# A change to a kernel

A Trainium2 kernel in raw Bass. Each change is traced through the code before it is run; then its result is given, and at the end why.

## The inputs

From the reference program:

~~~python
D_MODEL = 1024
BATCH = 1
SEQ = 1024
DEPTH = 2
CONV_WIDTH = D_MODEL // 2
CONV_HEADS = 8
CONV_K = 3
POOL_WIDTH = D_MODEL // 2
POOL_WINDOWS = (2, 4, 8, 16)
POOL_GROUPS = len(POOL_WINDOWS)
POOL_GROUP_DIM = POOL_WIDTH // POOL_GROUPS
MIX_WIDTH = CONV_WIDTH + POOL_WIDTH
IN_COLS = 4 * CONV_WIDTH + 2 * POOL_WIDTH
NORM_EPS = 1e-6
DEPTH_2 = 1
CHUNK = 64
Q_BLOCK = 128
GMLP_BLOCK = 128
A_GROUPS = 4
A_GDIM = 64
A_WIDTH = A_GROUPS * A_GDIM
B_HEADS = 4
B_QK_DIM = 64
B_V_DIM = 2 * B_QK_DIM
B_WIDTH = B_HEADS * B_V_DIM
C_HEADS = 4
C_HEAD_DIM = 64
C_WIDTH = C_HEADS * C_HEAD_DIM
IDX_HEADS = 8
IDX_DIM = 32
TOPK_MAX = 256
MIX_WIDTH_2 = A_WIDTH + B_WIDTH + C_WIDTH
FFN_HIDDEN = -(-8 * D_MODEL // (3 * 256)) * 256
OFF_A_U = 0
OFF_A_V = OFF_A_U + A_WIDTH
OFF_B_Q = OFF_A_V + A_WIDTH
OFF_B_K = OFF_B_Q + B_HEADS * 2 * B_QK_DIM
OFF_B_V = OFF_B_K + B_HEADS * 2 * B_QK_DIM
OFF_C_Q = OFF_B_V + B_WIDTH
OFF_C_K = OFF_C_Q + C_WIDTH
OFF_C_V = OFF_C_K + C_WIDTH
def setup_inputs(seed=0):
    out = dict(first_inputs(seed))
    for name, value in second_inputs(seed + 1).items():
        if name != "x":
            out[name + "_2"] = value
    return out
def setup_inputs(seed=0):
    import zlib
    import numpy as np
    out = dict(_drawn_inputs(seed))
    spreads = {}
    factors = {'gmlp_b_s_2': 3.404,
     'gmlp_ln_g_2': 7.49,
     'gmlp_ln_b_2': 37.571,
     'lam_q1_2': 4.993,
     'lam_k1_2': 3.666,
     'lam_k2_2': 3.278,
     'diff_subln_g_2': 5.303,
     'ln1_b_2': 2.675,
     'ln2_b_2': 2.84}
    for name, (base, spread) in spreads.items():
        noise = np.random.default_rng([zlib.crc32(name.encode()), seed]).standard_normal(out[name].shape)
        drawn = base * np.exp(spread * noise) if base else spread * noise
        out[name] = jnp.asarray(drawn.astype(out[name].dtype))
    for name, factor in factors.items():
        out[name] = (out[name] * factor).astype(out[name].dtype)
    return out
~~~

## The kernel

This version passes the check below. Parts that the changes do not touch are left out, as marked.

~~~python
import math
from contextlib import ExitStack, contextmanager
import concourse.bass as bass
from concourse import mybir
FP32 = mybir.dt.float32
FP32R = mybir.dt.float32r
INT32 = mybir.dt.int32
BF16 = mybir.dt.bfloat16
ALU = mybir.AluOpType
ACT = mybir.ActivationFunctionType
AX = mybir.AxisListType
P = 128
D = 1024
T = 1024
KT = D // P
# ... lines 16 to 20 left out
TAPS = 3
WINDOWS = (2, 4, 8, 16)
PAD = 8
RMS_EPS = 1e-6
P1_ROLES = 6
SPLIT = 4
# ... lines 27 to 71 left out
N_UNITS = 14
# ... lines 73 to 76 left out
UNIT_COLS = [P * n for n in range(2)] + [OFF_B_Q + P * n for n in range(8)] + [OFF_C_Q + P * n for n in range(4)]
# ... lines 78 to 94 left out
    def __init__(self, eng, sem, start=0):
        self.eng, self.sem, self.n, self.off = eng, sem, start, 0
# ... lines 97 to 116 left out
def build(nc, x, c, w_ada, b_ada, g_pre, w_in, w_conv, w_pool, pool_scale, w_out, g_post,
# ... lines 118 to 127 left out
    with ExitStack() as ctx:
        def sb(name, shape, dt=FP32):
            return ctx.enter_context(nc.sbuf_tensor(name, shape, dt))
        def sem(name):
            return ctx.enter_context(nc.semaphore(name))
# ... lines 133 to 135 left out
        act_region = sb("act_region", [P, 2 * KT, T])
        prob = [[act_region[:, r + m, :] for m in range(2)] for r in (2, 4, KT + 2)]
        probT = [act_region[:, KT + 4 + n, :] for n in range(2)]
        identity = sb("identity", [P, P])
        ones = sb("ones", [P, P])
# ... lines 141 to 144 left out
        c_col = sb("c_col", [P, KT])
# ... lines 146 to 162 left out
        with over() as t:
# ... lines 164 to 166 left out
            cu = t("cu", [P, TAPS - 1 + T])
            conv = t("conv", [P, T])
            gate_buf = t("gate_buf", [P, T])
            p_buf = t("p_buf", [P, PAD + T])
            win_a = t("win_a", [P, PAD + T])
            win_b = t("win_b", [P, PAD + T])
# ... lines 173 to 219 left out
        lam = sb("lam", [P, 2])
# ... lines 221 to 226 left out
        low_mask, high_mask = sb("low_mask", [P, 1], INT32), sb("high_mask", [P, 1], INT32)
        flag = sb("flag", [P, N_TS], INT32)
        cnt, need, sign, thr_s = (sb(n, [P, N_TS]) for n in ("cnt", "need", "sign", "thr_s"))
        neg_max = sb("neg_max", [P, 3, 2, 2])
        q_scale = sb("q_scale", [P, 2])
        o_ss = sb("o_ss", [P, TT, BH])
        den = sb("den", [P, N_ITEMS, 2])
        o_den = win_fix[:, 0:2, :].rearrange("p a (t h) -> p (a t) h", h=BH)
        c_den = sb("c_den", [P, CH])
        den_r = sb("den_r", [P, 2])
        rstd_col = sb("rstd_col", [P, TT])
        table = sb("table", [P, 1])
        sqs = [sq, sq_odd]
        sqs2 = [sq2, silu_buf]
# ... lines 241 to 249 stand in the diff
        x_tile = [sem(f"x_tile{t}") for t in range(TT)]
        scale_loaded = [sem(f"scale_loaded{t}") for t in range(KT)]
# ... lines 252 to 257 stand in the diff
        s_hi, s_lo = sem("s_hi"), sem("s_lo")
        t_ready = sem("t_ready")
        u_copied, c_used, b_used, gate_done, p_copied, gp_done = (
            sem(n) for n in ("u_copied", "c_used", "b_used", "gate_done", "p_copied", "gp_done"))
        y_conv, pooled, mixed, y_pool, wpool_ready = (
            sem(n) for n in ("y_conv", "pooled", "mixed", "y_pool", "wpool_ready"))
        o_copied, sq_ready, sq_added = sem("o_copied"), sem("sq_ready"), sem("sq_added")
        xsq_ready, p_half, gp_half = sem("xsq_ready"), sem("p_half"), sem("gp_half")
        diag_ready, rstd_spread = sem("diag_ready"), sem("rstd_spread")
        diag2_ready, rstd2_spread = sem("diag2_ready"), sem("rstd2_spread")
        late_loaded = [sem(f"late_loaded{n}") for n in range(2)]
        late_used, late_col, late_taken = sem("late_used"), sem("late_col"), sem("late_taken")
        x_even, x_odd, y_scaled = sem("x_even"), sem("x_odd"), sem("y_scaled")
        stat_done, var_ready, rstd_ready = sem("stat_done"), sem("var_ready"), sem("rstd_ready")
# ... lines 272 to 281 left out
        ROW_PSCALE = ROW_CONV + LAYERS * TAPS * CB
# ... lines 283 to 292 left out
        U_GROUP = [U_FFN + sum(2 * n + KT for n in GROUPS[:g]) + (SPLIT if g else 0) for g in range(len(GROUPS))]
# ... lines 294 to 327 left out
        def half(a):
            return slice(a * HALF, (a + 1) * HALF)
        def x_square(k):
            return (u_buf, conv, gate_buf, cu[:, TAPS - 1:])[k // 2][:, half(k % 2)]
        def tiles(a):
            return slice(a * TT // 2, (a + 1) * TT // 2)
        def staged(t):
            return act_region[:, t, :]
        def late_square(k):
            return (f_buf[:, half(0)], f_buf[:, half(1)], rstd2_diag[:, half(0)])[k - ON_DVE]
        def out_stat(t, c_):
            return o_ss[:, t, c_:c_ + 1]
        SUM_1, SUM_2, NEG_MEAN, RSTD = range(4)
        g_row, b_row = sq2, sum2
# ... lines 342 to 348 stand in the diff
            for t in range(TT):
                sp.dma_start(yT[:, t, :], x[0, t * P:(t + 1) * P, :]).then_inc(x_tile[t], 16)
            for t in range(KT):
                sp.dma_start(act_region[:, t, :], w_ada_v[0, :, t, D:2 * D]).then_inc(scale_loaded[t], 16)
            def load(u, slot, src):
                sp.wait_ge(hi_ready, 1 + u)
                sp.wait_ge(lo_ready, 1 + u)
                sp.dma_start(w_raw[slot][:], src).then_inc(raw_loaded[slot], 16)
            def load_in(l, u, slot, j, r):
                load(u, slot, w_in_v[l, :, :, bass.ds(ROLE_AT[r] + j * P, P)])
            def load_out(l, n):
                load(l * UL + P1_UNITS + n, n % 2, w_out_v[l, :, :, n % KT * P:(n % KT + 1) * P])
            for l in range(LAYERS):
                for q in range(P1_LOOP):
                    if l == 0 and q == 1:
                        for t in range(KT):
                            sp.wait_ge(x_tile[t], 16)
                            sp.dma_start(act_region[:, KT + t, :], w_ada_v[0, :, t, 0:D]).then_inc(shift_loaded[t], 16)
# ... lines 367 to 369 left out
                with loop(sp, CB - 1) as j:
                    for q, r in enumerate(ROLE_ORDER):
# ... lines 372 to 389 left out
            def unit_load(n):
# ... lines 391 to 396 left out
                src = w_in_2v[:, :, UNIT_COLS[n]:UNIT_COLS[n] + P] if n < N_UNITS else \
                    w_out_2v[:, :, (n - N_UNITS) % KT * P:((n - N_UNITS) % KT + 1) * P]
                sp.dma_start(w_raw[u % 2][:], src).then_inc(raw_loaded[u % 2], 16)
# ... lines 400 to 430 left out
            for g, n in enumerate(GROUPS):
                ug = U_GROUP[g]
                first = 0
                if g == 0:
                    for q in range(2 * SPLIT):
                        load(ug + q, (ug + q) % 2, w_gu(q % SPLIT // 2, q % 2))
                    ug, first = ug + SPLIT, SPLIT // 2
                with loop(sp, n - first) as j:
                    for r in range(2):
                        load(ug + 2 * (j + first) + r, (ug + r) % 2, w_gu(F_AT[g] + j + first, r))
# ... lines 441 to 463 left out
        def _(pool):
# ... lines 465 to 469 left out
            pool.sem_inc(id_ready, 1)
            own.did(g.memset(ones[:], 1.0))
            own.did(g.memset(cu[:, 0:TAPS - 1], 0.0))
            for b in (p_buf, win_a, win_b):
                own.did(g.memset(b[:, 0:PAD], 0.0))
# ... lines 475 to 477 left out
            for i, w in enumerate(WINDOWS):
# ... lines 479 to 481 left out
            for i, w in enumerate(WINDOWS):
# ... lines 483 to 488 left out
            pool.sem_inc(const_ready, 1)
            pool.wait_ge(rstd_spread, 2)
            pool.wait_ge(shift_loaded[KT - 1], 32)
# ... lines 492 to 564 left out
            for n, t in enumerate(ON_POOL):
# ... lines 566 to 570 left out
        def _(act):
            own = Tally(act, act_own)
            act.dma_start(c_col[:], c.rearrange("b (p t) -> (b p) t", t=KT)).then_inc(c_loaded, 16)
# ... lines 574 to 579 left out
            for k in range(2):
                for i, a in enumerate(((ln1_g, ln1_b), (ln2_g, ln2_b))[k]):
                    act.dma_start(params2_raw[ROW2_LN[k] + i * KT:ROW2_LN[k] + (i + 1) * KT, :], rows(a))\
                       .then_inc(par_loaded, 16)
            act.dma_start(params2_raw[ROW2_SUB:N_ROWS2, :], diff_subln_g).then_inc(par_loaded, 16)
            for i, a in enumerate((lam_q1, lam_k1, lam_q2, lam_k2)):
                act.dma_start(lam_rows[:, i, :], a.broadcast_to([P, BQK])).then_inc(lam_loaded, 16)
            for s_ in (gate_done, p_copied, gp_done, g_act):
                act.sem_inc(s_, 1)
            A = nc.scalar.activation
            act.wait_ge(c_loaded, 16)
            A(c_col[:], c_col[:], ACT.Silu).then_inc(silu_c, 1)
            act.sem_inc(hi_ready, 2)
            for t in range(TT):
                act.wait_ge(x_tile[t], 16)
                A(x_junk[t], yT[:, t, :], ACT.Square, accum_out=rstd_col[:, t:t + 1]).then_inc(x_squared, 1)
            act.wait_ge(const_ready, 1)
            own.did(A(table[:], ones[:, 0:1], ACT.Sqrt))
            act.wait_ge(var_ready, 1)
            A(rstd_col[:], rstd_col[:], ACT.Sqrt).then_inc(rstd_ready, 1)
            act.wait_ge(par_ready, 1)
            A(lam[:], lam[:], ACT.Exp).then_inc(lam_exp, 1)
            def hi_at(u):
                act.wait_ge(unit_done, 1 + u)
                act.wait_ge(raw_loaded[u % 2], 16 * (u // 2 + 1))
                A(w_hi[u % 2][:], w_raw[u % 2][:], ACT.Copy).then_inc(hi_ready, 1)
            def hi_next(base, j, per, r):
                act.wait_ge(unit_done, 1 + base + per * j + r + 2)
                s_ = (base + r) % 2
                act.wait_ge(raw_loaded[s_], j * (8 * per) + 16 * ((base + r) // 2 + 2))
                A(w_hi[s_][:], w_raw[s_][:], ACT.Copy).then_inc(hi_ready, 1)
            def root(chain, a):
                act.wait_ge(var_ready, chain + 1)
                A(rstd_col[:, tiles(a)], rstd_col[:, tiles(a)], ACT.Sqrt).then_inc(rstd_ready, 1)
            def in_hi(l, a, ks):
                for k in ks:
                    act.wait_ge(t_ready, (2 * l + a) * KT + k + 1)
                    A(act_hi[:, k, half(a)], yT[:, k, half(a)], ACT.Identity, bias=mod[:, l, k:k + 1]).then_inc(s_hi, 1)
            def y_hi(l, a, ks):
                for k in ks:
# ... lines 620 to 625 left out
                    A(act_hi[:, k, half(a)], yT[:, k, half(a)], ACT.Copy).then_inc(s_hi, 1)
# ... lines 627 to 632 left out
            def x_hi(a, ks):
                for k in ks:
                    x_updated(1, a, k)
                    A(act_hi[:, k, half(a)], xT[:, k, half(a)], ACT.Copy).then_inc(s_hi, 1)
            def o_taken(l, a, d):
# ... lines 638 to 643 left out
                A(yT[:, d, half(a)], o, ACT.Copy).then_inc(o_copied, 1)
            def role(l, j, r, split=False):
                n = CB * l + j
                if r == 0:
                    act.wait_ge(c_used, 1 + n)
                    A(u_buf[:], bank[0][:], ACT.Copy).then_inc(u_copied, 1)
# ... lines 650 to 652 left out
                if r == 4:
                    act.wait_ge(mixed, 1 + n)
                    A(wpool_now, wpool_sb[:, bass.ds(CB * l + j, 1), :].rearrange("p a d -> p (a d)"),
                      ACT.Copy).then_inc(wpool_ready, 1)
                    act.wait_ge(pooled, 1 + n)
                    if split:
                        A(p_buf[:, PAD + HALF:], bank[0][:, half(1)], ACT.Copy).then_inc(p_copied, 1)
                    else:
                        A(p_buf[:, PAD:], bank[0][:], ACT.Copy).then_inc(p_copied, 1)
                if r == 5:
                    act.wait_ge(y_pool, 1 + n)
                    if split:
                        act.wait_ge(gp_half, 2 * l + 1)
                        A(gp_buf[:, half(0)], gp_buf[:, half(0)], ACT.Silu).then_inc(gp_half, 1)
                        A(gp_buf[:, half(1)], bank[1][:, half(1)], ACT.Silu).then_inc(gp_done, 1)
                    else:
                        A(gp_buf[:], bank[1][:], ACT.Silu).then_inc(gp_done, 1)
            def p_first(l):
                act.wait_ge(unit_done, 2 + l * UL + 1)
                act.wait_ge(pooled, 1 + CB * l)
                A(p_buf[:, PAD:PAD + HALF], bank[0][:, half(1)], ACT.Copy).then_inc(p_half, 1)
            def gp_first(l):
# ... lines 675 to 681 stand in the diff
            in_hi(0, 0, range(KT))
            for l in range(LAYERS):
                base, out0 = l * UL, l * UL + P1_UNITS
                for q in range(P1_ROLES):
                    hi_at(base + q + 2)
                    if q == 0:
                        p_first(l)
                    if q == 1:
                        gp_first(l)
                    if l == 0 and q in (1, 2):
                        in_hi(0, 1, range(4 * (q - 1), 4 * q))
                    if l and q == 0:
                        root(3, 1)
                    if l and q in (1, 2):
# ... lines 696 to 704 left out
                for q, r in enumerate(HALF_ORDER[1]):
                    hi_at(base + P1_ROLES + q + 2)
                    role(l, 0, r, split=True)
                with loop(act, CB - 2) as j:
                    for q, r in enumerate(ROLE_ORDER):
                        hi_next(base + P1_LOOP, j, P1_ROLES, q)
                        role(l, j + 1, r)
                for q, r in enumerate(ROLE_ORDER):
# ... lines 713 to 720 left out
                own.did(A(table[:], ones[:, 0:1], ACT.Sqrt))
# ... lines 722 to 726 left out
                for d in range(KT):
# ... lines 728 to 741 left out
                    if l and d in (4, 5):
                        act.wait_ge(vw_loaded[d - 4], 16)
                        A(vw_hi[:, 4 * (d - 4):4 * (d - 3), :], vw_raw[:, 4 * (d - 4):4 * (d - 3), :], ACT.Copy)\
                            .then_inc(vw_hi_done, 1)
            def b_leave(t):
# ... lines 747 to 749 left out
                A(bv_nat[:, t, :], bank[0][:, half(t % 2)], ACT.Copy).then_inc(vc_copied, 1)
# ... lines 751 to 757 left out
            def v_hi(g, s_):
                act.wait_ge(vw_loaded[s_], 48)
                act.wait_ge(vc_done, TT)
                A(vw_hi[:, 4 * s_:4 * s_ + 4, :], vw_raw[:, 4 * s_:4 * s_ + 4, :], ACT.Copy).then_inc(vw_hi_done, 1)
            hi_next(U_IDX, 0, 2, 0)
            A(index_tmp, bank[2][0:64, :], ACT.Copy).then_inc(ik_copied, 1)
            for g in range(4):
                A(proj[32 * g:32 * g + 32, S_IK, :], bank[2][0:32, :], ACT.Copy).then_inc(ik_copied, 1)
            hi_next(U_IDX, 0, 2, 1)
            A(proj[:, S_IQ, :], bank[0][:], ACT.Copy).then_inc(iq_copied, 1)
            act.wait_ge(unit_done, 1 + U_IDX + 2 + 2)
            A(proj[:, S_IQ + 1, :], bank[1][:], ACT.Copy).then_inc(iq_copied, 1)
            act.wait_ge(raw_loaded[U_PROJ % 2 ^ 1], 16 * ((U_PROJ + 1) // 2 + 1))
            A(w_hi[(U_PROJ + 1) % 2][:], w_raw[(U_PROJ + 1) % 2][:], ACT.Copy).then_inc(hi_ready, 1)
# ... lines 772 to 787 left out
            def unit_hi(n):
# ... lines 789 to 791 left out
                A(w_hi[u % 2][:], w_raw[u % 2][:], ACT.Copy).then_inc(hi_ready, 1)
# ... lines 793 to 805 left out
            for t in range(TT):
# ... lines 807 to 811 left out
                A(cv_nat[:, t, :], o[:, A_W:HALF], ACT.Copy).then_inc(vc_copied, 1)
                bit_signs(t)
            act.wait_ge(wsT_done, 1)
            A(wsT, bank[2][:, 0:AG * P].rearrange("p (g t) -> p g t", g=AG), ACT.Copy).then_inc(wsT_copied, 1)
# ... lines 816 to 818 left out
            A(dist_bias[:], dist_bias[:], ACT.Copy, scale=-1.0).then_inc(dist_signed, 1)
            for n in range(2, N_UNITS):
# ... lines 821 to 833 left out
                if n < 6:
                    A(proj[:, UNIT_SLOT[n], :], o, ACT.Copy, scale=BQK ** -0.5 / slope(n - 2)).then_inc(p3_copied, 1)
                elif 10 <= n < 12:
                    A(proj[:, UNIT_SLOT[n], :], o, ACT.Copy, scale=q_scale[:, n - 10:n - 9]).then_inc(p3_copied, 1)
                else:
                    A(proj[:, UNIT_SLOT[n], :], o, ACT.Copy).then_inc(p3_copied, 1)
# ... lines 840 to 850 left out
            def turned(item, k):
# ... lines 852 to 856 left out
                A(probT[g % 2][:, 0:n], bank[2][:, 0:n], ACT.Copy).then_inc(pT_copied, 1)
            exps(0)
            for b in range(2):
                for a in range(2):
                    A(act_hi[:, b, a * HALF:(a + 1) * HALF], proj[:, S_AU + b, a * HALF:(a + 1) * HALF], ACT.Copy)\
                        .then_inc(s_hi, 1)
            for k in range(N_ITEMS):
# ... lines 864 to 867 left out
                if it == BH:
# ... lines 869 to 872 left out
                    A(o_nat(i), bank[3][:, 0:HALF].rearrange("p (a c) -> p a c", a=2), ACT.Copy).then_inc(ob_taken, 1)
                if groups_of(k) == 2:
                    turned(k, 1)
                if i and it == 2:
                    act.wait_ge(cT_done, i)
                    A(act_hi[:, 6:8, (i - 1) * P:i * P], cT_bank, ACT.Copy).then_inc(c_hi, 1)
# ... lines 879 to 881 left out
            own.did(A(table[:], ones[:, 0:1], ACT.Sqrt))
# ... lines 883 to 885 left out
            A(act_hi[:, 6:8, T - P:T], cT_bank, ACT.Copy).then_inc(c_hi, 1)
# ... lines 887 to 938 left out
            def f_rounded(f, at):
                act.wait_ge(f_mul, 1 + f + 1)
                A(f_hi[:, bass.ds(at, 1), :], f_buf[:].rearrange("p (a t) -> p a t", a=1), ACT.Copy)\
# ... lines 942 to 947 left out
            for g, n in enumerate(GROUPS):
                last = g == len(GROUPS) - 1
                ug, first = U_GROUP[g], 0
                if g == 0:
                    ug, first = ug + SPLIT, SPLIT // 2
                act.wait_ge(unit_done, 1 + ug + 2 * first + 1)
                with loop(act, n - first) as j:
                    f = F_AT[g] + first + j
                    hi_next(ug + 2 * first, j, 2, 0)
                    gated(f, 0)
                    hi_next(ug + 2 * first, j, 2, 1)
                    f_rounded(f, first + j)
# ... lines 960 to 963 left out
            own.did(A(table[:], ones[:, 0:1], ACT.Sqrt))
            for d in range(KT):
                hi_at(U_LAST + d + 2)
            def out_take(t):
                act.wait_ge(outT_done, t + 1)
                A(staged(t), bank[t % 2][:], ACT.Copy, accum_out=out_stat(t, SUM_1)).then_inc(out_copied, 1)
            def out_take_first(i):
                act.wait_ge(outT_done, TT // 2 + i + 1)
                t = TT // 2 + i
                A(staged(t)[:, half(0)], bank[i][:, half(0)], ACT.Copy, accum_out=out_stat(t, SUM_1)).then_inc(out_copied, 1)
            def out_square(t):
                act.wait_ge(out_mean, t + 1)
                A(act_region[:, KT + t, :], staged(t), ACT.Square, bias=out_stat(t, NEG_MEAN), accum_out=out_stat(t, RSTD))\
# ... lines 977 to 1008 left out
        def _(dve):
            v = nc.vector
            own = Tally(dve, dve_own)
            for s_ in (c_used, y_conv, pooled, y_pool, f_mul, late_taken):
                dve.sem_inc(s_, 1)
            dve.sem_inc(lo_ready, 2)
            for t in range(TT):
                dve.wait_ge(xT_done, t + 1)
                v.tensor_copy(xT[:, :, t * P:(t + 1) * P], bank[1 + t % 2][:].rearrange("p (k c) -> p k c", c=P))\
                 .then_inc(xT_ready, 1)
            def diagonal(a):
                v.tensor_tensor(rstd_diag[:, half(a)].rearrange("p (t c) -> p t c", c=P),
                                identity[:].unsqueeze(1).broadcast_to([P, TT // 2, P]),
                                rstd_col[:, tiles(a)].unsqueeze(2).broadcast_to([P, TT // 2, P]),
                                ALU.mult).then_inc(diag_ready, 1)
# ... lines 1024 to 1033 stand in the diff
                own.did(v.tensor_scalar(r, bank[3][:, a * HALF:a * HALF + TT // 2], 1.0 / D, RMS_EPS,
                                        ALU.mult, ALU.add))
# ... lines 1036 to 1068 stand in the diff
                                    ALU.add))
            def pre(l):
                own.did(v.scalar_tensor_tensor(pre_gain[:, l], mod[:, l, KT:2 * KT], 1.0,
                                               params[:, ROW_G_PRE + l * KT:ROW_G_PRE + (l + 1) * KT],
                                               ALU.add, ALU.mult))
            def post(l):
                own.did(v.tensor_tensor(post_gain[:, l], mod[:, l, 2 * KT:3 * KT],
                                        params[:, ROW_G_POST + l * KT:ROW_G_POST + (l + 1) * KT], ALU.mult))
            pre(0)
            def late_pieces(j, ts):
                for t in ts:
                    dve.wait_ge(late_loaded[t % 2], j * (8 * KT) + 16 * (t // 2 + 1))
                    ada_add(late_sum, late_piece[t % 2][:], t, late_used)
                    dve.wait_ge(late_used, j * KT + t + 1)
            def lo_at(u):
                dve.wait_ge(hi_ready, 1 + u + 2)
                v.tensor_tensor(w_lo[u % 2][:], w_raw[u % 2][:], f32(w_hi[u % 2][:]), ALU.subtract)\
                    .then_inc(lo_ready, 1)
# ... lines 1087 to 1096 left out
            def in_lo(l, a, ks):
                for k in ks:
                    dve.wait_ge(s_hi, (4 * l + a) * KT + k + 1)
                    v.scalar_tensor_tensor(act_lo[:, k, half(a)], yT[:, k, half(a)], mod[:, l, k:k + 1],
                                           f32(act_hi[:, k, half(a)]), ALU.add, ALU.subtract).then_inc(s_lo, 1)
# ... lines 1102 to 1123 left out
            def role(l, j, r, between=None):
                n = CB * l + j
                def col(row):
                    return params[:, bass.ds(row + j, 1)]
                if r == 1:
                    dve.wait_ge(u_copied, n + 1)
                    v.tensor_tensor(cu[:, TAPS - 1:], bank[1][:], u_buf[:], ALU.mult).then_inc(c_used, 1)
                    dve.wait_ge(c_used, 1 + n + 1)
                    tap = ROW_CONV + l * TAPS * CB
                    own.did(v.tensor_scalar(conv[:], cu[:, 0:T], col(tap), None, ALU.mult))
                    for k in range(1, TAPS):
                        own.did(v.scalar_tensor_tensor(conv[:], cu[:, k:k + T], col(tap + k * CB), conv[:],
# ... lines 1136 to 1143 left out
                if r == 4:
                    dve.wait_ge(p_copied, 1 + n + 1)
                    own.did(v.tensor_tensor(win_a[:, PAD:], p_buf[:, PAD:], p_buf[:, PAD - 1:PAD - 1 + T], ALU.add))
                    src, dst = win_a, win_b
                    for k in range(len(WINDOWS) - 1):
                        s = 2 << k
                        own.did(v.scalar_tensor_tensor(dst[:, PAD:], src[:, PAD - s:PAD - s + T],
                                                       win_on[:, k, bass.ds(j, 1)], src[:, PAD:],
                                                       ALU.mult, ALU.add))
                        src, dst = dst, src
                        if between and k == 1:
                            between()
                    own.did(v.tensor_tensor(src[:, PAD:PAD + 16], src[:, PAD:PAD + 16],
                                            win_fix[:, bass.ds(j, 1), :].rearrange("p a t -> p (a t)"), ALU.mult))
                    v.scalar_tensor_tensor(win_a[:, PAD:], src[:, PAD:], win_inv[:, bass.ds(j, 1)], p_buf[:, PAD:],
                                           ALU.mult, ALU.subtract).then_inc(pooled, 1)
                    dve.wait_ge(pooled, 1 + n + 1)
                if r == 5:
                    dve.wait_ge(gp_done, 1 + n + 1)
                    dve.wait_ge(mixed, 1 + n + 1)
                    v.scalar_tensor_tensor(yT[:, bass.ds(CB + j, 1), :].rearrange("p a t -> p (a t)"), bank[2][:],
                                           col(ROW_PSCALE + l * CB), gp_buf[:], ALU.mult, ALU.mult)\
                        .then_inc(y_pool, 1)
                    if l == 0:
                        dve.wait_ge(late_col, j + 2)
                        v.tensor_tensor(mod_all[:, bass.ds((ADA_EARLY + j) * KT, KT)], bank[3][:, 0:KT],
# ... lines 1170 to 1183 stand in the diff
                    for q in range(P1_ROLES):
                        lo_at(base + q + 2)
                        if q == 0:
                            in_scale(0, 1, range(KT))
                        if q in (1, 2):
                            in_lo(0, 1, range(4 * (q - 1), 4 * q))
                        if q >= 3:
                            late_pieces(0, range(2 * (q - 3), 2 * (q - 2)))
                else:
                    lo_at(base + 2)
                    rooted(3, 1)
                    y_normed(0, 1, range(2))
                    lo_at(base + 3)
                    y_normed(0, 1, range(2, 6))
                    lo_at(base + 4)
                    y_normed(0, 1, range(6, KT))
                    lo_at(base + 5)
                    rooted(4, 1)
                    in_scale(1, 1, range(2))
                    for k in range(2, KT):
                        in_lo(1, 1, range(k - 2, k - 1))
                        in_scale(1, 1, range(k, k + 1))
                        if k == 2:
                            lo_at(base + 6)
                        if k == 5:
                            lo_at(base + 7)
                    in_lo(1, 1, range(KT - 2, KT))
                dve.wait_ge(s_lo, (4 * l + 2) * KT)
                for q, r in enumerate((4, None, 1, 2, 3, 5)):
                    if l == 0 or q != 1:
                        lo_at(base + P1_ROLES + q + 2)
                    role(l, 0, r, (lambda: lo_at(base + P1_ROLES + 3)) if l and q == 0 else None)
                    if l == 0 and r is None:
                        late_pieces(0, range(6, KT))
                with loop(dve, CB - 2, own, 8) as j:
                    for q, r in enumerate(ROLE_ORDER):
# ... lines 1220 to 1223 left out
                for q, r in enumerate(ROLE_ORDER):
# ... lines 1225 to 1236 left out
                for d in range(KT):
                    lo_at(out0 + d + 2)
                    if d < 2:
                        y_lo(l, 1, range(4 * d, 4 * d + 4))
                for d in range(KT):
                    lo_at(out0 + KT + d + 2)
# ... lines 1243 to 1249 left out
                    if l == 0:
# ... lines 1251 to 1254 left out
                        if d == 5:
                            in_scale(1, 0, range(6, KT))
                            in_lo(1, 0, range(4))
                        if d == 6:
                            in_lo(1, 0, range(4, KT))
# ... lines 1260 to 1286 left out
            for n, (i, a, w, hh) in enumerate(ROUNDS):
# ... lines 1288 to 1303 left out
            for q, i in enumerate(range(SEL0, TT)):
# ... lines 1305 to 1321 left out
            def bit_step(s_, spare=(buf_b, proj[:, S_SPARE2, :])):
                v.tensor_scalar(cand[:], thr[:], bit_val[:, s_:s_ + 1], None, ALU.bitwise_or).then_inc(cand_ready, 1)
                dve.wait_ge(cand_ready, s_ + 1)
                for n, i in enumerate(COUNT_TILES):
# ... lines 1326 to 1363 left out
            def mixer_scale():
# ... lines 1365 to 1367 left out
                for row, op in ((ln_g_row, ALU.mult), (ln_b_row, ALU.add)):
                    own.did(v.tensor_tensor(av_nat, av_nat, row.unsqueeze(1).broadcast_to([P, TT, A_W]), op))
# ... lines 1370 to 1387 left out
            dve.sem_inc(bits_done, 1)
# ... lines 1389 to 1408 left out
            def biased(item):
# ... lines 1410 to 1412 left out
                for p_, q in enumerate(pairs_of(item)):
# ... lines 1414 to 1473 left out
            for k in range(N_ITEMS):
# ... lines 1475 to 1487 left out
                if k == MIX_CHUNKS:
                    dve.wait_ge(pool_lo, N_UNITS + 2)
                    dve.sem_inc(lo_ready, N_UNITS + 2)
# ... lines 1491 to 1546 left out
            for d in range(KT):
                lo_at(U_OUT2 + d + 2)
# ... lines 1549 to 1551 left out
            for d in range(KT):
                lo_at(U_OUT2 + KT + d + 2)
# ... lines 1554 to 1569 left out
            lo_at(U_FFN + 2)
            ln_center(1, range(KT))
            x1_start(0, range(3))
            lo_at(U_FFN + 3)
# ... lines 1574 to 1579 left out
            lo_at(U_FFN + 4)
            for k in range(2, KT):
                x1_lo(1, range(k - 2, k - 1))
                ln_scale(1, range(k, k + 1))
                if k == 4:
                    lo_at(U_FFN + 5)
            x1_lo(1, range(KT - 2, KT))
            dve.sem_inc(acc_added, 2)
# ... lines 1588 to 1596 left out
            for f in range(SPLIT // 2):
                lo_at(U_FFN + SPLIT + 2 * f + 2)
# ... lines 1599 to 1601 left out
                lo_at(U_FFN + SPLIT + 2 * f + 3)
# ... lines 1603 to 1609 left out
            for g, n in enumerate(GROUPS):
                last = g == len(GROUPS) - 1
                ug, first = U_GROUP[g], 0
                if g == 0:
                    ug, first = ug + SPLIT, SPLIT // 2
                dve.wait_ge(unit_done, 1 + ug + 2 * first + 1)
                with loop(dve, n - first) as j:
                    f = F_AT[g] + first + j
                    lo_next(ug + 2 * first, j, 2, 0)
                    lo_next(ug + 2 * first, j, 2, 1)
                    f_product(f, 0)
                    f_low(f, first + j)
# ... lines 1622 to 1630 left out
            for d in range(KT):
                lo_at(U_LAST + d + 2)
# ... lines 1633 to 1659 left out
            for d in range(KT):
                if d + 2 < KT:
                    lo_at(U_LAST + KT + d + 2)
# ... lines 1663 to 1674 left out
                var_of(t)
                if t > TT // 2 + 1:
                    out_norm(t - 1)
            out_norm(TT - 1, parts=2)
        @block.tensor
        def _(pe):
            mm = nc.tensor.matmul
            pe.sem_inc(mixed, 1)
            pe.wait_ge(id_ready, 1)
            tr = nc.tensor.transpose
            for t in range(TT):
                pe.wait_ge(x_tile[t], 16)
                if t >= 2:
                    pe.wait_ge(xT_ready, t - 1)
# ... lines 1689 to 1694 stand in the diff
               identity[0:N_ROWS2, 0:N_ROWS2]).then_inc(par_T, 1)
            def columns(src, out):
                for k in range(KT):
                    i = mm(out[:, k:k + 1], src[:, k * P:(k + 1) * P], ones[:, 0:1], start=True, stop=True)
                return i
            def token_cols(src, o, a, first, last):
                for t in range(TT // 2):
                    i_ = mm(o[:, a * HALF + t:a * HALF + t + 1], src[:, a * HALF + t * P:a * HALF + (t + 1) * P],
                            ones[:, 0:1], start=first and t == 0, stop=last and t == TT // 2 - 1)
                return i_
# ... lines 1705 to 1727 stand in the diff
                pe.wait_ge(hi_ready, 1 + u + 2)
                pe.wait_ge(lo_ready, 1 + u + 2)
                for k in range(kt):
                    if split is not None:
                        pe.wait_ge(sems[0], split + k + 1)
                        pe.wait_ge(sems[1], split + k + 1)
                    for w, a in ((w_hi, hi), (w_hi, lo), (w_lo, hi)):
                        for h in range(2):
                            i = mm(bank[pair][:, h * HALF:(h + 1) * HALF], w[slot][:, k, :],
                                   a[:, k, h * HALF:(h + 1) * HALF],
                                   start=(k == 0 and w is w_hi and a is hi), stop=(k == kt - 1 and w is w_lo))
                i.then_inc(unit_done, 1)
            def half_product(u, b, a, wait_split=None, order=range(KT), hi=act_hi, lo=act_lo, between=None, tokens=None):
                pe.wait_ge(hi_ready, 1 + u + 2)
# ... lines 1742 to 1744 left out
                for k in order:
# ... lines 1746 to 1749 left out
                    for w, x_ in ((w_hi, hi), (w_hi, lo), (w_lo, hi)):
                        i_ = mm(o, w[u % 2][:, k, :], x_[:, k, tokens], start=(k == order[0] and w is w_hi and x_ is hi),
                                stop=(k == order[-1] and w is w_lo))
                i_.then_inc(unit_done, 1)
            def half_pair(u, banks, a, wait_split, kt=KT, hi=act_hi, lo=act_lo, tokens=None, second=None):
# ... lines 1755 to 1757 left out
                def row(n, k):
                    for w, x_ in ((w_hi, hi), (w_hi, lo), (w_lo, hi)):
                        i_ = mm(bank[banks[n]][:, half(a)], w[(u + n) % 2][:, k, :], x_[:, k, tokens],
# ... lines 1761 to 1763 left out
                for k in range(kt):
                    wait_split(k)
                    row(0, k)
# ... lines 1767 to 1771 left out
                    if 2 < k < kt - 1:
                        row(1, k - 3)
                for k in range(kt - 4, kt):
                    row(1, k)
# ... lines 1776 to 1778 left out
            def by_halves(u, slot, pair):
                pe.wait_ge(hi_ready, 1 + u + 2)
                pe.wait_ge(lo_ready, 1 + u + 2)
                for h in range(2):
                    for k in range(KT):
                        for w, a in ((w_hi, act_hi), (w_hi, act_lo), (w_lo, act_hi)):
                            i = mm(bank[pair][:, half(h)], w[slot][:, k, :], a[:, k, half(h)],
                                   start=(k == 0 and w is w_hi and a is act_hi), stop=(k == KT - 1 and w is w_lo))
                    i.then_inc(unit_done if h else turn_half, 1)
            def mixing(l, j):
# ... lines 1789 to 1792 left out
                for h in range(2):
                    i = mm(bank[2][:, h * HALF:(h + 1) * HALF], wpool_now,
                           win_a[:, PAD + h * HALF:PAD + (h + 1) * HALF], start=True, stop=True)
                i.then_inc(mixed, 1)
                if l == 0:
                    pe.wait_ge(late_used, (j + 1) * KT)
                    pe.wait_ge(gate_done, 1 + n + 1)
                    columns(late_sum, bank[3]).then_inc(late_col, 1)
# ... lines 1801 to 1823 left out
            def x_stat(a, k0):
                for k in (k0, k0 + 1):
                    pe.wait_ge(xsq_ready, a * KT + k + 1)
                    for t in range(TT // 2):
                        i = mm(bank[3][:, a * HALF + t:a * HALF + t + 1], x_square(k)[:, t * P:(t + 1) * P], ones[:, 0:1],
# ... lines 1829 to 1831 left out
            for l in range(LAYERS):
                base, out0 = l * UL, l * UL + P1_UNITS
                for q, r in enumerate(HALF_ORDER[0]):
# ... lines 1835 to 1853 left out
                for q, r in enumerate(HALF_ORDER[1]):
# ... lines 1855 to 1901 left out
            def v_chunk(n, between=(), middle=None):
# ... lines 1903 to 1908 left out
                for k in range(KT):
# ... lines 1910 to 1916 left out
                    for c_, (x_, w) in enumerate(((act_hi, vw_hi), (act_lo, vw_hi), (act_hi, vw_lo))):
                        i_ = mm(o, x_[:, k, t * P:(t + 1) * P], w[:, k, :], start=(k == 0 and c_ == 0),
# ... lines 1919 to 1924 left out
            def index_round(n):
# ... lines 1926 to 1932 left out
                for g in range(4):
# ... lines 1934 to 1936 left out
                    mm(bank[1 + g // 2][:, (g % 2) * HALF:(g % 2) * HALF + w],
                       proj[at, S_IQ + hh, i * P:(i + 1) * P], proj[at, S_IK, a:a + w],
                       start=True, stop=True).then_inc(score_mm, 1)
            def unit(n, pair, between=()):
# ... lines 1941 to 1943 left out
                for k in range(KT):
                    for w, a in ((w_hi, act_hi), (w_hi, act_lo), (w_lo, act_hi)):
                        for h in range(2):
                            i_ = mm(bank[pair][:, h * HALF:(h + 1) * HALF], w[u % 2][:, k, :],
# ... lines 1948 to 1977 left out
            for n in range(2, N_UNITS):
# ... lines 1979 to 1985 left out
                if n == MIX_AFTER:
                    pe.wait_ge(v_normed, 1)
                    for c_ in range(MIX_CHUNKS):
                        b, a = divmod(c_, 2)
                        for gg in range(2):
                            for t in range(HALF // P):
                                tt = a * (HALF // P) + t
                                i_ = mm(bank[2 + a][AD * gg:AD * (gg + 1), b * HALF + t * P:b * HALF + (t + 1) * P],
# ... lines 1994 to 1997 left out
            def logits(q):
# ... lines 1999 to 2005 left out
                if picked:
                    pe.wait_ge(sel_done, i - SEL0 + 1)
                    for m in range(2):
                        mm(bank[m][:, off:off + w], one_id[:], sel_bias[:, sel_at(i) + a:sel_at(i) + a + w],
                           start=True, stop=False)
                for m in range(2):
                    at = slice(64 * m, 64 * m + 64)
                    i_ = mm(bank[m][:, off:off + w], proj[at, q_, i * P:(i + 1) * P], proj[at, k_, a:a + w],
# ... lines 2014 to 2026 left out
            def values(item, k):
# ... lines 2028 to 2034 left out
                for t in range(i + 1):
# ... lines 2036 to 2040 left out
                    i_ = mm(o, probT[g % 2][:, t * P:(t + 1) * P], w, start=(t == 0), stop=(t == i))
# ... lines 2042 to 2087 left out
            def ln_mean(a):
                pe.wait_ge(z_added, (a + 1) * (KT - 1))
                mm(bank[2][:, half(a)], ones[:], sum2[:, half(a)], start=True, stop=False)
                pe.wait_ge(z_ready, (a + 1) * KT)
                mm(bank[2][:, half(a)], ones[:], z[:, KT - 1, half(a)], start=False, stop=True).then_inc(mean_mm, 1)
            def ln_variance(a):
# ... lines 2094 to 2097 left out
                for n, src in enumerate(sums):
                    for t in range(TT // 2):
                        i_ = mm(bank[3][:, a * HALF + t:a * HALF + t + 1], src[:, t * P:(t + 1) * P], ones[:, 0:1],
                                start=n + t == 0, stop=n == len(sums) - 1 and t == TT // 2 - 1)
                i_.then_inc(var_mm, 1)
            def ln_spread(a):
                pe.wait_ge(diag2_ready, a + 1)
                mm(bank[2][:, half(a)], ones[:], rstd2_diag[:, half(a)], start=True, stop=True).then_inc(rstd2_spread, 1)
# ... lines 2106 to 2138 left out
            def down_rows(r, slot, k, n):
                for w, x_ in ((w_hi, f_hi), (w_hi, f_lo), (w_lo, f_hi)):
                    for h in range(2):
                        i_ = mm(bank[2 + r][:, half(h)], w[slot][:, k, :], x_[:, k, half(h)],
# ... lines 2143 to 2145 left out
            for g, n in enumerate(GROUPS):
                ug, first = U_GROUP[g], 0
                if g == 0:
                    ug, first = ug + SPLIT, SPLIT // 2
                with loop(pe, n - first) as j:
                    f = F_AT[g] + first + j
                    for r, pair_used in ((0, g_act), (1, f_mul)):
                        pe.wait_ge(pair_used, 1 + f)
                        product(ug + 2 * (j + first) + r, (ug + r) % 2, r)
# ... lines 2155 to 2226 left out
~~~

## The check

Each version is built for the chip and then run in the instruction-level simulator with its race detector on. The run must end, and the outputs must be finite and agree with the reference within bounds. A version can fail by a data race, a semaphore race, a deadlock, NaN or inf, wrong values, a read of memory that it has not written, or a refusal by the build. The simulator fills memory that was never written with NaN and refuses most reads of bytes that still belong to an earlier tile. The race detector takes semaphore waits and drains, with what follows from them, as order. Queue order serves between TensorE's matmuls and transposes, except in the row-tile case below; on another engine it does not order a compute instruction's write after an earlier compute instruction's read, whatever the distance. It also counts as data races, when nothing orders them, two engines on one PSUM bank and 32-partition quadrant, reads included; two matmuls from different row tiles of one tiling mode into one bank and quadrant; and two Pool instructions in which different Q7 cores both read or both write the same 16 partitions, the cores being counted from each operand's start partition. A wait on an engine's compute instruction covers its earlier compute instructions. Most reads of SBUF or PSUM bytes last written under another tensor's name are refused, padding included.

## Change 1, to the kernel above

~~~diff
--- before.py
+++ after.py
@@ -241,9 +241,10 @@
         rstd_diag = sq_sum
         late_piece, late_sum = [sq, sq_sum], sq_odd
         ada_sum, shift_sum = conv, u_buf
+        scale_row, shift_row = cu[0:1, TAPS - 1:TAPS - 1 + T], p_buf[0:1, PAD:PAD + T]
         x_junk = [u_buf[:], gate_buf[:], gp_buf[:], sq[:], sq_odd[:], win_a[:, PAD:], win_b[:, PAD:], p_buf[:, PAD:]]
         bank = [ctx.enter_context(nc.psum_tensor(f"pair{i}", [P, T], FP32)) for i in range(4)]
-        scale_cols, shift_cols = bank[0][:, 256:256 + KT], bank[3][:, 0:KT]
+        scale_cols, shift_cols = bank[0][:, 256:256 + KT], bank[1][:, 256:256 + KT]
         raw_loaded = [sem(f"raw_loaded{s}") for s in range(2)]
         hi_ready, lo_ready, unit_done = sem("hi_ready"), sem("lo_ready"), sem("unit_done")
         par_loaded, small_loaded = sem("par_loaded"), sem("small_loaded")
@@ -252,6 +253,7 @@
         shift_loaded = x_tile
         c_loaded, x_squared, mod_ready = sem("c_loaded"), sem("x_squared"), sem("mod_ready")
         ada_used, ada_col = sem("ada_used"), sem("ada_col")
+        row_summed, row_copied = sem("row_summed"), sem("row_copied")
         const_ready, id_ready = sem("const_ready"), sem("id_ready")
         par_T, par_ready, xT_done, xT_ready = sem("par_T"), sem("par_ready"), sem("xT_done"), sem("xT_ready")
         silu_c, turn_half = sem("silu_c"), sem("turn_half")
@@ -342,7 +344,7 @@
         ON_POOL = (0, 1, 2, 4)
         ON_DVE = 5
         ADA_EARLY = 2
-        SHIFT_ON_PE = 6
+        ROW_PIECES, SCALE_ON_DVE, SHIFT_ON_DVE, SHIFT_COLS = (0, 2, 4, 6), (1, 3, 5, 7), (1, 3, 5), (7,)
         block = ctx.enter_context(nc.Block())
         @block.sync
         def _(sp):
@@ -675,7 +677,9 @@
                 act.wait_ge(unit_done, 2 + l * UL + 2)
                 act.wait_ge(y_pool, 1 + CB * l)
                 A(gp_buf[:, half(0)], bank[1][:, half(1)], ACT.Copy).then_inc(gp_half, 1)
-            for r in range(2):
+            for r, row in enumerate((scale_row, shift_row)):
+                act.wait_ge(row_summed, r + 1)
+                A(row, bank[3][0:1, :], ACT.Copy).then_inc(row_copied, 1)
                 act.wait_ge(raw_loaded[r], 16)
                 A(w_hi[r][:], w_raw[r][:], ACT.Copy).then_inc(hi_ready, 1)
             act.wait_ge(mod_ready, 1)
@@ -1024,10 +1028,6 @@
             dve.wait_ge(x_squared, TT)
             own.did(v.tensor_scalar(rstd_col[:], rstd_col[:], 1.0 / D, RMS_EPS, ALU.mult, ALU.add))
             v.reciprocal(rstd_col[:], rstd_col[:]).then_inc(var_ready, 1)
-            dve.wait_ge(rstd_ready, 1)
-            dve.wait_ge(const_ready, 1)
-            for a in range(2):
-                diagonal(a)
             def rooted(chain, a):
                 dve.wait_ge(stat_done, chain)
                 r = rstd_col[:, tiles(a)]
@@ -1036,33 +1036,42 @@
                 v.reciprocal(r, r).then_inc(var_ready, 1)
                 dve.wait_ge(rstd_ready, chain + 1)
                 diagonal(a)
+            def ada_add(acc, piece, t, used, first=0):
+                if t == first:
+                    i = v.tensor_scalar(acc[:], piece, c_col[:, t:t + 1], None, ALU.mult)
+                else:
+                    i = v.scalar_tensor_tensor(acc[:], piece, c_col[:, t:t + 1], acc[:], ALU.mult, ALU.add)
+                i.then_inc(used, 1)
+            def scale_add(n):
+                t = SCALE_ON_DVE[n]
+                dve.wait_ge(scale_loaded[t], 16)
+                ada_add(ada_sum, act_region[:, t, :], t, ada_used, SCALE_ON_DVE[0])
+                dve.wait_ge(ada_used, n + 1)
+            def shift_add(n):
+                t = SHIFT_ON_DVE[n]
+                dve.wait_ge(shift_loaded[t], 32)
+                ada_add(shift_sum, act_region[:, KT + t, :], t, ada_used, SHIFT_ON_DVE[0])
+                dve.wait_ge(ada_used, len(SCALE_ON_DVE) + n + 1)
+            dve.wait_ge(silu_c, 1)
+            scale_add(0)
+            dve.wait_ge(rstd_ready, 1)
+            dve.wait_ge(const_ready, 1)
+            for a in range(2):
+                diagonal(a)
+            scale_add(1)
             dve.wait_ge(par_T, 1)
             own.did(v.tensor_copy(params[:, 0:N_ROWS], bank[0][:, 0:N_ROWS]))
             own.did(v.tensor_copy(params2[:, 0:N_ROWS2], bank[0][:, HALF:HALF + N_ROWS2]))
+            dve.sem_inc(par_ready, 1)
+            scale_add(2)
             dve.wait_ge(lam_loaded, 16 * 4)
             for m in range(2):
                 own.did(v.tensor_tensor(lam_rows[:, 2 * m, :], lam_rows[:, 2 * m, :], lam_rows[:, 2 * m + 1, :],
                                         ALU.mult))
                 own.did(v.tensor_reduce(lam[:, m:m + 1], lam_rows[:, 2 * m, :], AX.X, ALU.add))
             dve.sem_inc(par_ready, 1)
-            dve.wait_ge(silu_c, 1)
+            scale_add(3)
             own.did(v.reciprocal(win_fix[:], win_fix[:]))
-            def ada_add(acc, piece, t, used):
-                if t == 0:
-                    i = v.tensor_scalar(acc[:], piece, c_col[:, t:t + 1], None, ALU.mult)
-                else:
-                    i = v.scalar_tensor_tensor(acc[:], piece, c_col[:, t:t + 1], acc[:], ALU.mult, ALU.add)
-                i.then_inc(used, 1)
-            for t in range(KT):
-                dve.wait_ge(scale_loaded[t], 16)
-                ada_add(ada_sum, act_region[:, t, :], t, ada_used)
-                dve.wait_ge(ada_used, t + 1)
-            def shift_add(ts):
-                for t in ts:
-                    dve.wait_ge(shift_loaded[t], 32)
-                    ada_add(shift_sum, act_region[:, KT + t, :], t, ada_used)
-                    dve.wait_ge(ada_used, KT + t + 1)
-            shift_add(range(2))
             mod_all = mod[:].rearrange("p l n -> p (l n)")
             dve.wait_ge(ada_col, 1)
             own.did(v.tensor_tensor(mod_all[:, KT:2 * KT], scale_cols, params[:, ROW_B_ADA + KT:ROW_B_ADA + 2 * KT],
@@ -1170,14 +1179,17 @@
                                         params[:, bass.ds(ROW_B_ADA + (ADA_EARLY + j) * KT, KT)], ALU.add)\
                             .then_inc(late_taken, 1)
             in_scale(0, 0, range(KT))
-            shift_add(range(2, SHIFT_ON_PE))
-            for r in range(2):
-                lo_at(r)
+            shift_add(0)
+            shift_add(1)
+            lo_at(0)
+            shift_add(2)
             dve.wait_ge(ada_col, 2)
             v.tensor_tensor(mod_all[:, 0:KT], shift_cols, params[:, ROW_B_ADA:ROW_B_ADA + KT], ALU.add)\
              .then_inc(mod_ready, 1)
             dve.wait_ge(mod_ready, 1)
-            in_lo(0, 0, range(KT))
+            in_lo(0, 0, range(4))
+            lo_at(1)
+            in_lo(0, 0, range(4, KT))
             for l in range(LAYERS):
                 base, out0 = l * UL, l * UL + P1_UNITS
                 if l == 0:
@@ -1689,6 +1701,21 @@
                 for k in range(KT):
                     i = tr(bank[1 + t % 2][:, k * P:(k + 1) * P], yT[:, t, k * P:(k + 1) * P], identity[:])
                 i.then_inc(xT_done, 1)
+            def piece_row(n, src, there):
+                t = ROW_PIECES[n]
+                pe.wait_ge(*there)
+                for h in range(2):
+                    i = mm(bank[3][0:1, half(h)], c_col[:, t:t + 1], src[:, half(h)], start=n == 0,
+                           stop=n == len(ROW_PIECES) - 1)
+                return i
+            def scale_piece(n):
+                t = ROW_PIECES[n]
+                return piece_row(n, act_region[:, t, :], (scale_loaded[t], 16))
+            def shift_piece(n):
+                t = ROW_PIECES[n]
+                return piece_row(n, act_region[:, KT + t, :], (shift_loaded[t], 32))
+            pe.wait_ge(silu_c, 1)
+            scale_piece(0)
             pe.wait_ge(par_loaded, 16 * 10)
             tr(bank[0][:, 0:N_ROWS], params_raw[0:N_ROWS, :], identity[0:N_ROWS, 0:N_ROWS])
             tr(bank[0][:, HALF:HALF + N_ROWS2], params2_raw[0:N_ROWS2, :],
@@ -1705,23 +1732,36 @@
             def spread(a, n):
                 pe.wait_ge(diag_ready, n)
                 mm(bank[2][:, half(a)], ones[:], rstd_diag[:, half(a)], start=True, stop=True).then_inc(rstd_spread, 1)
+            def row_columns(row, o):
+                for k in range(KT):
+                    i = mm(o[:, k:k + 1], row[:, k * P:(k + 1) * P], ones[0:1, 0:1], start=False, stop=k == KT - 1)
+                return i
+            scale_piece(1)
             pe.wait_ge(const_ready, 1)
+            scale_piece(2)
             pe.wait_ge(xT_ready, TT)
             for a in range(2):
                 spread(a, a + 1)
-            pe.wait_ge(ada_used, KT)
+            scale_piece(3).then_inc(row_summed, 1)
             pe.wait_ge(par_ready, 1)
-            columns(ada_sum, scale_cols).then_inc(ada_col, 1)
-            for t in range(SHIFT_ON_PE, KT):
+            pe.wait_ge(ada_used, len(SCALE_ON_DVE))
+            for k in range(KT):
+                mm(scale_cols[:, k:k + 1], ada_sum[:, k * P:(k + 1) * P], ones[:, 0:1], start=k == 0, stop=False)
+            pe.wait_ge(row_copied, 1)
+            row_columns(scale_row, scale_cols).then_inc(ada_col, 1)
+            for n in range(len(ROW_PIECES) - 1):
+                shift_piece(n)
+            shift_piece(len(ROW_PIECES) - 1).then_inc(row_summed, 1)
+            for t in SHIFT_COLS:
                 pe.wait_ge(shift_loaded[t], 32)
                 for k in range(KT):
                     mm(shift_cols[:, k:k + 1], act_region[:, KT + t, k * P:(k + 1) * P], c_col[:, t:t + 1],
-                       start=t == SHIFT_ON_PE and k == 0, stop=False)
-            pe.wait_ge(ada_used, KT + SHIFT_ON_PE)
+                       start=t == SHIFT_COLS[0] and k == 0, stop=False)
+            pe.wait_ge(ada_used, len(SCALE_ON_DVE) + len(SHIFT_ON_DVE))
             for k in range(KT):
-                i = mm(shift_cols[:, k:k + 1], shift_sum[:, k * P:(k + 1) * P], ones[:, 0:1], start=False,
-                       stop=k == KT - 1)
-            i.then_inc(ada_col, 1)
+                mm(shift_cols[:, k:k + 1], shift_sum[:, k * P:(k + 1) * P], ones[:, 0:1], start=False, stop=False)
+            pe.wait_ge(row_copied, 2)
+            row_columns(shift_row, shift_cols).then_inc(ada_col, 1)
             pe.sem_inc(unit_done, 2)
             pe.sem_inc(late_col, 1)
             def product(u, slot, pair, split=None, kt=KT, hi=act_hi, lo=act_lo, sems=(s_hi, s_lo)):
~~~

### Trace

1. Hunks in order.
- Names: `scale_row` is `cu[0:1, 2:1026]`, `shift_row` is `p_buf[0:1, 8:1032]`; `shift_cols` moves from `bank[3][:, 0:8]` to `bank[1][:, 256:264]`.
- Semaphores: `row_summed` and `row_copied` are new.
- Constants: `SHIFT_ON_PE` is replaced by `ROW_PIECES` (0,2,4,6), `SCALE_ON_DVE` (1,3,5,7), `SHIFT_ON_DVE` (1,3,5), `SHIFT_COLS` (7,).
- ACT: two row copies out of `bank[3][0:1, :]`, each before one `w_hi` copy.
- DVE, first hunks: the `rstd_ready`/`const_ready` waits and `diagonal` calls move below `scale_add(0)`; the scale adds are interleaved; a second `dve.sem_inc(par_ready, 1)` appears before the `lam` work.
- DVE, later hunk: three shift adds, with `lo_at(0)` and `lo_at(1)` spread around them.
- PE: `piece_row` products into `bank[3]` partition 0, `row_columns`, and new start/stop flags on both column sums.

2. Are all eight pieces summed once? Scale: PE takes 0,2,4,6 and DVE 1,3,5,7. Shift: PE rows 0,2,4,6, DVE 1,3,5, and PE columns 7. Each is 0..7 once. `ada_add(..., first)` gets 1 in both cases, so t = 1 takes `tensor_scalar` and initializes `conv` or `u_buf`.

3. Do the `ada_used` counts agree? `scale_add(n)` waits n + 1, giving 1..4. `shift_add(n)` waits 4 + n + 1, giving 5..7. PE waits 4 for the scale sum and 4 + 3 = 7 for the shift sum. They match.

4. `bank[3]` handover. `scale_piece(0)` writes partition 0 of both banks with start. `scale_piece(3).then_inc(row_summed, 1)` makes 1; ACT waits 1, copies, and increments `row_copied` to 1. PE waits for 1 before `row_columns(scale_row, ...)`, which precedes `shift_piece(0)`, so the restart of `bank[3]` follows the ACT read. The second round uses 2 and 2. PE then passes `row_copied` 2 before any product. Operands are lhsT [128,1] and rhs [128,512], which give output [1,512], one bank each.

5. `scale_cols` in `bank[0]` and the has_written bits. Only k = 0 of the first loop carries start, and columns 1..7 find cleared bits and overwrite. That start clears bits over the params columns too, but not their data. DVE's reads of `bank[0][:, 0:N_ROWS]` could collide with this matmul; PE waits `par_ready` 1, and the new increment follows both `own.did` copies. That access is ordered. `row_columns` then adds with start False.

6. `shift_cols` in `bank[1]`. The x transposes used `bank[1]`, and DVE read it; `pe.wait_ge(xT_ready, TT)` precedes. The start is on t = 7, k = 0, and the rest carry no start. DVE reads at `ada_col` 2, before `mod_ready`. ACT's `in_hi` comes after its wait for `mod_ready`, and `in_lo` waits `s_hi`. When the first product writes `bank[1]`, it depends on `s_hi`/`s_lo` in lines left out in part; `in_lo` itself comes after `mod_ready`.

7. K = 1 products after K = 128 products on the same columns: is that a different row tile? Both start at row 0. The printed `logits` accumulates a `one_id` product and then a 64-row product in one bank, so the shape is not new. The Trainium skill, in its PSUM page, restricts different row tiles of one tiling mode; here the sizes differ. No firm fault is found.

8. Row buffers. `p_buf[:, PAD:]` was the square scratch for x tile 7 on ACT. The shift copy comes after `act.wait_ge(var_ready, 1)`, which follows DVE's wait for `x_squared` 8, so the writes are ordered. `cu[0:1, 2:]` does not touch Pool's memset of columns 0..1. `u_buf` as `shift_sum` is written by DVE after the same `x_squared` wait.

9. The moved `par_ready` increment: who waits on it? PE waits 1, as intended. ACT's unchanged lines are `act.wait_ge(par_ready, 1)` and `A(lam[:], lam[:], ACT.Exp).then_inc(lam_exp, 1)`. No diff hunk touches them. Before the change the only increment shown came after both `tensor_reduce` writes of `lam`. Now value 1 is reached after the params copies, and the reductions come before value 2.

10. Could another ACT wait close this? Before the Exp, ACT has waited for `x_squared`'s inputs, `const_ready` and `var_ready` 1. The last comes from DVE's first reciprocal, far before `lam`. Nothing refers to `lam_loaded` or to a later DVE instruction. DVE after the increment runs `scale_add(2)` (a wait for piece 5 and a 1024-column add), waits `lam_loaded` 64, then multiplies and reduces for m = 0 and 1. ACT, idle at the wait, starts Exp at once.

11. Consequence: ACT reads and writes `lam` [128,2] in place while DVE's `lam[:, m:m + 1]` writes have no order against it. Exp also consumes contents that no printed line has written, so NaN is read. DVE's later write lands over the Exp result, leaving the raw dot products in `lam`. `lam_exp` no longer certifies the exponential.

12. Remaining order checks: DVE `lo_at(0)` needs `hi_ready` 3. ACT reaches that after `row_summed` 1 and 2 in turn; the first comes from scale only. `lo_at(1)` needs `hi_ready` 4, hence `row_summed` 2, which PE gives before waiting for `ada_used` 7. `in_lo(0..3)` needs `s_hi`, which ACT issues after `mod_ready`. No cycle appears.

13. Weighing: the ACT Exp against the DVE reductions on `lam` is unordered on every schedule. The same mistake could also surface as an unwritten read or NaN at the Exp, because ACT will get there first in time. The defect itself is a missing order between two engines on the same SBUF bytes, so a data race is the likeliest report.

Verdict before the run: it fails with a data race (chance of passing: 4 in 100).

### Result

The version read memory that it had not written, or went out of bounds.

~~~text
RuntimeError: Attempt to read data for sbuf tensor lam (id: 67) accessed memory that's uninitialized
~~~

## Trying a fix

Steps 9 to 11 found this: the unwritten `lam` in the message is what the ACT `Exp` reads after `par_ready` 1, now given before the reductions. ACT must wait for 2. PE needs only the params copies, so its wait and the early increment stay.

~~~diff
--- before.py
+++ after.py
@@ -600,5 +600,5 @@
             act.wait_ge(var_ready, 1)
             A(rstd_col[:], rstd_col[:], ACT.Sqrt).then_inc(rstd_ready, 1)
-            act.wait_ge(par_ready, 1)
+            act.wait_ge(par_ready, 2)
             A(lam[:], lam[:], ACT.Exp).then_inc(lam_exp, 1)
             def hi_at(u):
~~~

The second `par_ready` increment follows both `tensor_reduce` writes, so the Exp then reads written bytes in order. DVE reaches it needing only loads, the params transposes and ACT results that precede the Exp, so no cycle closes. ACT's row copies come later and hold back only later PE and DVE work. A second fault may remain hidden in the accumulations in `bank[0]` and `bank[1]` or in left-out waits, but none is visible. Chance of passing: 88 in 100.

The patched version passed the check.

The run confirms the pairing of the ACT wait with the second increment; the patched version was not run on a chip. The patch cures the fault and gives up none of the change. The forecast's "needing only loads" is false: DVE also waits for `const_ready` and `xT_done`. So is "hold back only later PE and DVE work": SP's loads wait on `hi_ready` too. What the left-out lines hold stays unproven.

## Why change 1 failed

The deciding rule, that never-written memory may as a rule not be read, is the checker's; the missing order is in the code. Before the change the only printed increment came after both reductions, so a wait for one was enough. A chip would be harmed too: the Trainium skill's architecture page says the engines run in parallel and synchronize only through semaphores.

The trace in hindsight. The step that missed the outcome is 13, which chose a data race as "the likeliest report". It admitted that ACT "will get there first in time" and then ranked by the kind of defect instead of by the first event. Step 10's own list shows the order: ACT stands ready while DVE still has work and a wait to finish. The check refuses an unwritten read, so it stopped there.

Step 11 also says "so NaN is read" as though the value would travel on; the read itself was refused. Step 12 says that ACT reaches `hi_ready` 3 "after `row_summed` 1 and 2 in turn"; `row_summed` 1 is enough for 3, and `row_summed` 2 is needed for 4. Step 7 found no firm fault in the K = 1 products after K = 128; the patched version keeps them and passes, which shows only that the checker accepts them.

To carry over. When a change adds an earlier increment to a semaphore, check every unchanged wait on it for what its value now covers. If the consumer arrives before the first write ever of the buffer in the simulated run, expect an unwritten read rather than a race report.
